# A change to a kernel

A Trainium2 kernel in Tile. Each change is traced through the code before it is run; then its result is given, and at the end why.

## The inputs

From the reference program:

~~~python
D_MODEL = 1024
BATCH = 1
SEQ = 256
DEPTH = 1
N_META = 16
BLOCK = 128
PAD_FRONT = BLOCK - N_META
N_HEADS = 8
QK_NOPE = 64
QK_ROPE = 32
V_DIM = 64
Q_LORA = 256
KV_LORA = 128
ROPE_THETA = 10000.0
ATTN_SCALE = (QK_NOPE + QK_ROPE) ** -0.5
ATTN_WIDTH = N_HEADS * V_DIM
CONV_DIM = 512
CONV_GROUPS = 8
CONV_W = 3
MIX_WIDTH = ATTN_WIDTH + CONV_DIM
IN_COLS = Q_LORA + KV_LORA + QK_ROPE + 3 * CONV_DIM
SPLITS = [Q_LORA, Q_LORA + KV_LORA, Q_LORA + KV_LORA + QK_ROPE,
          Q_LORA + KV_LORA + QK_ROPE + CONV_DIM, Q_LORA + KV_LORA + QK_ROPE + 2 * CONV_DIM]
N_GROUPS = 4
EXPERTS_PER_GROUP = 8
N_EXPERTS = N_GROUPS * EXPERTS_PER_GROUP
TOP_K = 2
D_FF = 256
EPS = 1e-6
NEG_INF = -1e30
CHUNK = 64
Q_BLOCK = 128
DA_HEADS = 4
DA_HEAD_DIM = 64
DA_V_DIM = 2 * DA_HEAD_DIM
DA_WIDTH = DA_HEADS * DA_V_DIM
ALIBI_MAX = 8.0
RET_HEADS = 4
RET_QK_DIM = 64
RET_V_DIM = 128
RET_WIDTH = RET_HEADS * RET_V_DIM
MIX_WIDTH_2 = DA_WIDTH + RET_WIDTH
DA_V_COLS = DA_WIDTH
def setup_inputs(seed=0):
    out = dict(first_inputs(seed))
    for name, value in second_inputs(seed + 1).items():
        if name != "x":
            out[name + "_2"] = value
    return out
def setup_inputs(seed=0):
    import zlib
    import numpy as np
    out = dict(_drawn_inputs(seed))
    spreads = {}
    factors = {'b_group_router': 3.972,
     'attn_norm_g_2': 2.908,
     'da_lambda_q2_2': 7.501,
     'da_lambda_k2_2': 5.629,
     'da_subln_g_2': 7.81,
     'ffn_norm_g_2': 3.974,
     'router_group_b_2': 8.0,
     'router_expert_b_2': 8.0,
     'final_norm_g_2': 8.045,
     'da_lambda_q1_2': 8.0}
    for name, (base, spread) in spreads.items():
        noise = np.random.default_rng([zlib.crc32(name.encode()), seed]).standard_normal(out[name].shape)
        drawn = base * np.exp(spread * noise) if base else spread * noise
        out[name] = __import__('jax').numpy.asarray(drawn.astype(out[name].dtype))
    for name, factor in factors.items():
        out[name] = (out[name] * factor).astype(out[name].dtype)
    return out
~~~

## The kernel

This version passes the check below. Parts that the changes do not touch are left out, as marked.

~~~python
import collections
import math
from contextlib import ExitStack
import numpy as np
import concourse.bass as bass
import concourse.tile as tile
from concourse import mybir
from concourse._compat import with_exitstack
F32 = mybir.dt.float32
F32R = mybir.dt.float32r
BF = mybir.dt.bfloat16
I32 = mybir.dt.int32
U32 = mybir.dt.uint32
AF = mybir.ActivationFunctionType
OP = mybir.AluOpType
AX = mybir.AxisListType
PSUM = bass.MemoryType.PSUM
D = 1024
T = 256
NM = 16
TA = T + NM
EPS = 1e-6
NEG = -1e30
NSLOT = 24
CH = 2048
ZA = 416
C = 64
def _consts():
    p = np.arange(128)
    c = {}
    c["ident"] = np.eye(128)
    c["iota"] = np.broadcast_to(np.arange(256), (128, 256))
    c["pslot"] = p[:, None] + 128.0 * np.arange(16)[None, :]
    c["goff"] = np.broadcast_to(256.0 * np.arange(8), (128, 8))
    c["eoff"] = np.broadcast_to(float(C) * np.arange(32), (128, 32))
    c["gid"] = np.broadcast_to(np.arange(32) // 8, (128, 32))
    c["before"] = (p[:, None] < p[None, :]).astype(float)
    tri = np.where(p[None, :] <= p[:, None], 0.0, NEG)
    c["mask"] = np.concatenate([np.zeros((128, 144)), tri], 1)
    c["freq"] = np.broadcast_to(
        (np.float32(1.0) / np.power(np.float32(10000.0), np.arange(0, 32, 2, dtype=np.float32) / np.float32(32))),
        (128, 16))
    c["mpos"] = (p - 16.0)[:, None]
    dist = np.abs(p[:, None] - p[None, :]).astype(float)
    dist = np.where(p[None, :] // 64 <= p[:, None] // 64, dist, 1e32)
    c["dist"] = np.concatenate([128.0 + p[:, None] - p[None, :], dist], 1)
    c["heads"] = (p[:, None] // 16 == np.arange(512)[None, :] // 64).astype(float)
    rel = np.arange(256)[None, :] - p[:, None]
    for h in range(4):
        g = math.log1p(-2.0 ** (-5.0 - h))
        c[f"dec{h}"] = np.where(rel >= 0, np.exp(g * np.maximum(rel, 0)), 0.0)
    return {k: np.ascontiguousarray(v, np.float32) for k, v in c.items()}
CONST_GROUPS = [["ident", "iota", "pslot", "goff", "eoff", "gid"], ["mask", "freq", "mpos", "before"],
                ["dist", "dec0", "dec1", "dec2", "dec3"], ["heads"]]
SMALL = [("qn", 2), ("kvn", 1), ("aon", 4), ("con", 4), ("cw", 12), ("pmn", 8), ("sub", 1),
         ("gn1", 8), ("an2", 8), ("gn2", 8), ("br1", 40), ("br2", 40)]
def _offsets(items):
    off, r = 0, {}
    for n, w in items:
        r[n] = (off, w)
        off += w
    return r, off
def layout(i):
# ... lines 64 to 77 left out
    o["wukv"] = ukv
    o["wo"] = kt(g("w_out")).reshape(128, 4, CH).transpose(1, 0, 2)
    o["sgu"] = np.concatenate([kt(g("w_sh_gate")), kt(g("w_sh_up"))], 2).reshape(128, 2, CH).transpose(1, 0, 2)
    o["sd"] = kt(g("w_sh_down")).reshape(128, 2048)
    def experts(wg, wu, wd, fw):
        kc = CH // (4 * fw)
        gu = np.concatenate([wg, wu], 2)
        gu = gu.reshape(16, 2, 8 // kc, kc, 128, 2 * fw).transpose(0, 2, 4, 3, 1, 5).reshape(16, 8 // kc, 128, CH)
        dn = wd.reshape(16, 2, fw // 256, 2, 128, 2, 512).transpose(0, 5, 2, 4, 3, 1, 6)
        return gu, dn.reshape(16, fw // 128, 128, CH)
    o["gu1"], o["dn1"] = experts(g("w_gate"), g("w_up"), g("w_down"), 256)
    o["gu2"], o["dn2"] = experts(g("expert_w_gate_2"), g("expert_w_up_2"), g("expert_w_down_2"), 512)
    w = kt(g("w_in_2"))
    nat = lambda a: w[:, :, a:a + 512].reshape(128, 2, CH).transpose(1, 0, 2)
    tr = lambda a: w[:, :, a:a + 512].reshape(128, 8, 2, 2, 128).transpose(2, 0, 3, 1, 4).reshape(2, 128, CH)
    o["wi2"] = np.stack([nat(2560), tr(0), tr(512), nat(1024), tr(1536), nat(2048)])
    o["wo2"] = kt(g("w_out_2")).reshape(128, 4, CH).transpose(1, 0, 2)
    o["wr"] = np.stack([np.concatenate([kt(g(a)), np.zeros((128, 8, 4), np.float32), kt(g(b))], 2).reshape(128, 320)
                        for a, b in (("w_group_router", "w_expert_router"),
                                     ("router_group_w_2", "router_expert_w_2"))])
    o["rows"] = np.stack([g("post_mix_norm"), g("pre_ffn_norm"), g("post_ffn_norm"), g("ffn_norm_g_2"),
                          f["final_norm_g_2"]])
    col = lambda v, n: v.reshape(n, 128).T
    row = lambda v: np.broadcast_to(v.reshape(1, -1), (128, v.size))
    pad = np.full((128, 4), NEG, np.float32)
    sm = {
        "qn": col(g("q_norm"), 2), "kvn": col(g("kv_norm"), 1), "aon": col(g("attn_out_norm"), 4),
        "con": col(g("conv_out_norm"), 4), "cw": g("conv_w").reshape(3, 4, 128).transpose(2, 1, 0).reshape(128, 12),
        "pmn": col(g("pre_mix_norm"), 8), "sub": col(g("da_subln_g_2"), 1),
        "gn1": col(g("pre_ffn_norm"), 8), "an2": col(g("attn_norm_g_2"), 8), "gn2": col(g("ffn_norm_g_2"), 8),
        "br1": np.concatenate([row(g("b_group_router")), pad, row(g("b_expert_router"))], 1),
        "br2": np.concatenate([row(g("router_group_b_2")), pad, row(g("router_expert_b_2"))], 1),
    }
    o["lam"] = np.concatenate([row(g(f"da_lambda_{n}_2")) for n in ("q1", "k1", "q2", "k2")], 1)
    o["small"] = np.concatenate([sm[n] for n, _ in SMALL], 1)
    cs = _consts()
    for n, grp in enumerate(CONST_GROUPS):
        o[f"c{n}"] = np.concatenate([cs[k] for k in grp], 1)
    return {k: np.ascontiguousarray(v) for k, v in o.items()}
class Builder:
    def __init__(self, ctx, tc, a, out):
        self.ctx, self.tc, self.nc, self.a, self.out = ctx, tc, tc.nc, a, out
        self.P = ctx.enter_context(tc.tile_pool(name="keep", bufs=1))
        self.S = ctx.enter_context(tc.tile_pool(name="slots", bufs=1))
        self.empty = collections.deque(range(NSLOT))
        self.held = {}
        self.T = ctx.enter_context(tc.tile_pool(name="temps", bufs=2))
        self.ps = ctx.enter_context(tc.tile_pool(name="banks", bufs=8, space=PSUM))
        cs = {k: v.shape[1] for k, v in _consts().items()}
        self.coff = [_offsets([(k, cs[k]) for k in grp]) for grp in CONST_GROUPS]
        self.soff, self.sn = _offsets(SMALL)
    def slot(self, shape, name, dt=F32):
        i = self.empty.popleft()
        t = self.S.tile(shape, dt, name=name, tag=f"s{i}")
        self.held[id(t)] = (i, t)
        return t
    def free(self, *tiles):
        for t in tiles:
            self.empty.append(self.held.pop(id(t))[0])
    def bank(self):
        return self.ps.tile([128, 512], F32, name="bank")
    def tmp(self, shape, name, dt=F32, bufs=1):
        return self.T.tile(shape, dt, name=name, bufs=bufs)
    def chunk(self, ap):
        t = self.slot([128, CH], "chunk")
        n = ap.shape[-1]
        self.nc.sync.dma_start(t[:, :n], ap)
        return t
    def const(self, t, n, eng):
        offs, w = self.coff[n]
        eng.dma_start(t[:, :w], self.a[f"c{n}"])
        return {k: t[:, o:o + w] for k, (o, w) in offs.items()}
    def rows(self, first, n):
        t = self.slot([128, n, D], "rows")
        r = self.a["rows"]
        self.nc.sync.dma_start(t, bass.AP(tensor=r.tensor, offset=r.offset + first * D, ap=[[0, 128], [D, n], [1, D]]))
        return t
    def rsqrt(self, v, n):
        r = self.tmp([128, 8], "rs", bufs=4)[:, :n]
        self.nc.gpsimd.tensor_tensor(r, v, self.mhalf[:, :n], op=OP.pow)
        return r
    def rms(self, ss, n, width):
        v = self.tmp([128, 8], "ms", bufs=3)
        self.nc.vector.tensor_scalar(v[:, :n], ss, 1.0 / width, EPS, op0=OP.mult, op1=OP.add)
        return self.rsqrt(v[:, :n], n)
    def sumsq(self, eng, out, x, j):
        if eng == "act":
            self.nc.scalar.activation(j, x, AF.Square, accum_out=out)
        else:
            self.nc.vector.scalar_tensor_tensor(j, x, 1.0, x, op0=OP.mult, op1=OP.mult, accum_out=out)
    def evac(self, n, out, in_, scale=None):
        if n % 2:
            if scale is None:
                self.nc.vector.tensor_copy(out, in_)
            else:
                self.nc.vector.tensor_scalar(out, in_, scale, None, op0=OP.mult)
        else:
            self.nc.scalar.activation(out, in_, AF.Copy, scale=1.0 if scale is None else scale)
    def setup(self):
        nc, P, a = self.nc, self.P, self.a
        self.h = P.tile([128, 2, D], F32, name="h")
# ... lines 179 to 182 left out
        self.k = self.const(P.tile([128, self.coff[0][1]], F32, name="const0"), 0, nc.scalar)
        self.small = P.tile([128, self.sn], F32, name="small")
        nc.scalar.dma_start(self.small, a["small"])
        self.pos = P.tile([128, 2], I32, name="pos")
        nc.scalar.dma_start(self.pos, a["pos"])
        self.s = {k: self.small[:, o:o + w] for k, (o, w) in self.soff.items()}
        self.bef = P.tile([128, 128], BF, name="bef")
        self.onesb = P.tile([128, 128], BF, name="onesb")
        self.ones = P.tile([128, 2], F32, name="ones")
        self.ehalf = P.tile([128, 32], BF, name="ehalf")
        self.GS = P.tile([128, 1024], F32R, name="GS")
        self.mhalf = P.tile([128, 8], F32, name="mhalf")
        nc.gpsimd.memset(self.mhalf, -0.5)
    def late_setup(self, before):
        nc = self.nc
        nc.gpsimd.tensor_copy(self.bef, before)
        nc.gpsimd.tensor_scalar(self.ehalf, self.k["eoff"], 1.0 / 128, None, op0=OP.mult)
        nc.gpsimd.memset(self.onesb, 1.0)
        nc.gpsimd.memset(self.ones, 1.0)
    def squares(self, ss, x, t, junk, halves=(0, 1)):
        for e in halves:
            sl = slice(e * 512, e * 512 + 512)
            self.sumsq("act", ss[:, t, e:e + 1], x[:, t, sl], junk[:, sl])
    def root(self, r, ss, t):
        V = self.nc.vector
        V.tensor_scalar(ss[:, t, 2:3], ss[:, t, 0:1], 1.0 / D, EPS, op0=OP.mult, op1=OP.add)
        V.scalar_tensor_tensor(ss[:, t, 3:4], ss[:, t, 1:2], 1.0 / D, ss[:, t, 2:3], op0=OP.mult, op1=OP.add)
        self.nc.gpsimd.tensor_tensor(r[:, t:t + 1], ss[:, t, 3:4], self.mhalf[:, 0:1], op=OP.pow)
    def norms(self):
        return self.tmp([128, 2, 4], "nss", bufs=3), self.tmp([128, 2], "nr", bufs=3)
    def spread(self, p, r, n=128):
        self.nc.tensor.transpose(p, r.to_broadcast([n, 128]), self.k["ident"][:n, :n])
    def mixer1(self):
        nc, a, s = self.nc, self.a, self.s
        V, A, PE = nc.vector, nc.scalar, nc.tensor
# ... lines 218 to 221 left out
        def sub(shape):
            n = int(np.prod(shape[1:]))
            v = gen[:shape[0], off[0]:off[0] + n]
            off[0] += n
            if len(shape) == 2:
                return v
            names = "abcd"[:len(shape) - 1]
            return v.rearrange(f"p ({' '.join(names)}) -> p {' '.join(names)}",
                               **{c: d for c, d in zip(names[1:], shape[2:])})
        self.late_setup(k1["before"])
        xT = [self.slot([128, 4, TA], "xT"), self.slot([128, 4, TA], "xT")]
# ... lines 233 to 239 left out
        xs = self.slot([128, 2, D], "xs")
        ss = sub([128, 4])
# ... lines 242 to 292 left out
        V.tensor_scalar(posf, posf, 16.0, None, op0=OP.add)
# ... lines 294 to 299 left out
        V.tensor_scalar(nn, nn, big, None, op0=OP.add)
# ... lines 301 to 314 left out
        def rope(dst, src, cosb, sinb, n):
            u = ru[:, :32 * n].rearrange("p (a b c) -> p a b c", b=2, c=16)
            v = rv[:, :32 * n].rearrange("p (a b c) -> p a b c", b=2, c=16)
            V.tensor_tensor(u, src, cosb, op=OP.mult)
            V.tensor_tensor(v, src, sinb, op=OP.mult)
            V.tensor_tensor(dst[:, :, 0], u[:, :, 0], v[:, :, 1], op=OP.subtract)
            V.tensor_tensor(dst[:, :, 1], u[:, :, 1], v[:, :, 0], op=OP.add)
# ... lines 322 to 325 left out
        def conv(i, done):
            for j in range(2):
                ck = self.chunk(a["wc"][2 * i + j])
                w = ck.rearrange("p (m k c) -> p m k c", m=2, k=8)
                for m in range(2):
                    p = bank()
                    for k in range(8):
                        PE.matmul(p[:, :258], w[:, m, k], x_(k, NM - 2, TA), start=k == 0, stop=k == 7)
                    done(2 * j + m, p[:, :258])
                self.free(ck)
# ... lines 336 to 405 left out
        scale = float(np.float32((64 + 32) ** -0.5))
        P0 = self.slot([128, 8, 144], "P0")
        P1 = [self.slot([128, 4, TA], "P1"), self.slot([128, 4, TA], "P1")]
        P = lambda t, j: P0[:, j] if t == 0 else P1[j // 4][:, j % 4]
# ... lines 410 to 431 left out
        mT = self.slot([128, 8, T], "mT")
        cw = s["cw"]
        y = mT[:, 4:8]
        def conv_done(m, p):
            V.tensor_scalar(y[:, m], u[:, m, 0:T], cw[:, 3 * m:3 * m + 1], None, op0=OP.mult)
            for j in (1, 2):
                V.scalar_tensor_tensor(y[:, m], u[:, m, j:j + T], cw[:, 3 * m + j:3 * m + j + 1], y[:, m],
                                       op0=OP.mult, op1=OP.add)
            V.tensor_tensor(y[:, m], p[:, 2:258], y[:, m], op=OP.mult)
            A.activation(u[:, m, 0:T], y[:, m], AF.Square)
            A.activation(y[:, m], y[:, m], AF.Copy, scale=s["con"][:, m:m + 1])
            t, e = divmod(m, 2)
            V.reciprocal(sm[:, t, 4 * e:4 * e + 4], sm[:, t, 4 * e:4 * e + 4])
            for j in range(4 * e, 4 * e + 4):
                V.tensor_scalar(P(t, j), P(t, j), sm[:, t, j:j + 1], None, op0=OP.mult)
        conv(2, conv_done)
        self.free(*xT)
        mix = self.slot([128, 2, D], "mix")
        tot = sub([128, T])
        ra = []
        def feat_tot(sq):
            V.tensor_reduce(tot, sq.rearrange("p k t -> p t k"), axis=AX.X, op=OP.add)
        def feat_rstd(r=None):
            p = bank()
            for t in range(2):
                PE.matmul(p[:, t:t + 1], tot[:, t * 128:t * 128 + 128], self.ones[:, 0:1], start=True, stop=True)
            if r is None:
                return self.rms(p[:, 0:2], 2, 512)
            q = sub([128, 2])
            V.tensor_tensor(q, r, r, op=OP.mult)
            V.tensor_tensor(q, p[:, 0:2], q, op=OP.mult)
            f = self.rms(q, 2, 512)
            V.tensor_tensor(f, f, r, op=OP.mult)
            return f
        def w_out(t, c, cks):
            pc = [bank(), bank()]
            for e in range(2):
                for k in range(4):
                    PE.matmul(pc[e], mT[:, 4 * c + k, t * 128:t * 128 + 128],
                              cks[k // 2][:, (k % 2) * D + e * 512:(k % 2) * D + e * 512 + 512],
                              start=k == 0, stop=k == 3)
                if c == 0 and t == 0 and e == 0:
                    ra.append(feat_rstd())
            return pc
        pT = self.slot([128, 2, 8, 128], "pT")
        sqa = self.slot([128, 4, T], "sqa")
        def turn_p(t):
            for e in range(2):
                hs = range(4 * e, 4 * e + 4)
                for kb in range(t + 1):
                    p = bank()
                    for j in hs:
                        PE.transpose(p[:, (j % 4) * 128:(j % 4) * 128 + 128],
                                     P(t, j)[:, NM + kb * 128:NM + kb * 128 + 128], id_)
                    self.evac(kb, pT[:, kb, 4 * e:4 * e + 4], p.rearrange("p (a b) -> p a b", b=128))
                src = P0[:, 4 * e:4 * e + 4, 0:NM] if t == 0 else P1[e][:, :, 0:NM]
                A.activation(pm[t][0][:, 64 * e:64 * e + 64].rearrange("p (h m) -> p h m", m=NM), src, AF.Copy)
            p = bank()
            PE.transpose(p[:, 0:128], pm[t][0], id_)
            self.evac(1, pm[t][1], p[:, 0:128])
        def attend(t):
            po = bank()
            for i in range(4):
                PE.matmul(po[:, i * 128:i * 128 + 128], vm[:, i * 128:i * 128 + 128], pm[t][1], start=True, stop=False)
                for e in range(2):
                    j = 2 * i + e
                    o = po[e * 64:e * 64 + 64, i * 128:i * 128 + 128]
                    for kb in range(t + 1):
                        PE.matmul(o, v[:, kb, j * 64:j * 64 + 64], pT[:, kb, j], start=False, stop=kb == t)
            pv = po.rearrange("p (m q) -> p m q", q=128)
            V.tensor_tensor(mT[:, 0:4, t * 128:t * 128 + 128], pv, s["aon"][:, :, None].to_broadcast([128, 4, 128]),
                            op=OP.mult)
            A.activation(sqa[:, :, t * 128:t * 128 + 128], pv, AF.Square)
        feat_tot(u[:, :, 0:T])
        turn_p(0)
        rc = feat_rstd(rx[:, 0:2])
        self.free(u)
        woc = [self.chunk(a["wo"][j]) for j in (2, 3)]
        def conv_out(t):
            for e, p in enumerate(w_out(t, 1, woc)):
                A.activation(mix[:, t, e * 512:e * 512 + 512], p, AF.Copy, scale=rc[:, t:t + 1])
        conv_out(0)
        attend(0)
        turn_p(1)
        self.free(P0, *P1)
        conv_out(1)
        self.free(*woc)
        attend(1)
        feat_tot(sqa)
        self.free(pT, v, cT)
        g1 = self.rows(0, 2)
        woa = [self.chunk(a["wo"][j]) for j in (0, 1)]
        pa = [w_out(t, 0, woa) for t in range(2)]
        self.free(*woa, gen, mT)
        moe = MoE(self, 1, g1[:, 1])
        ss, r = self.norms()
        def mixed(t):
            for e in range(2):
                me = mix[:, t, e * 512:e * 512 + 512]
                V.scalar_tensor_tensor(me, pa[t][e], ra[0][:, t:t + 1], me, op0=OP.mult, op1=OP.add)
            self.squares(ss, mix, t, moe.xg[:, t])
            self.root(r, ss, t)
            for e in range(2):
                sl = slice(e * 512, e * 512 + 512)
                V.tensor_tensor(mix[:, t, sl], mix[:, t, sl], g1[:, 0, sl], op=OP.mult)
            for e in range(2):
                sl = slice(e * 512, e * 512 + 512)
                V.scalar_tensor_tensor(h[:, t, sl], mix[:, t, sl], r[:, t:t + 1], h[:, t, sl], op0=OP.mult, op1=OP.add)
        mixed(0)
        moe.turn(0)
        moe.squares(0)
        mixed(1)
        moe.root(0)
        moe.logits(0)
        moe.shared_in(0)
        moe.pick(0)
        moe.turn(1)
        moe.squares(1)
        moe.root(1)
        moe.logits(1)
        moe.place(0)
        moe.shared_in(1)
        moe.pick(1)
        moe.split(0)
        moe.shared_act(0)
        moe.split(1)
        moe.shared_act(1)
        moe.shared_out(0)
        moe.place(1)
        moe.rest(1)
        moe.shared_out(1)
        self.free(mix, sqa, g1, moe.xg, moe.xT)
        return moe
    def between(self, moe):
        ss, r = self.norms()
        made = {}
        def after(e):
            if e == 0:
                made["rows"], made["xs"], made["junk"] = self.rows(2, 1), self.slot([128, 2, D], "xs"), self.slot(
                    [128, 2, D], "junk")
            sl = slice(e * 512, e * 512 + 512)
            for t in range(2):
                self.squares(ss, moe.acc, t, made["junk"][:, t], (e,))
                self.nc.vector.tensor_tensor(made["xs"][:, t, sl], moe.acc[:, t, sl], made["rows"][:, 0, sl], op=OP.mult)
        self.link = moe.acc, made, ss, r
        return after
    def mixer2(self):
        nc, a, s = self.nc, self.a, self.s
        V, A, PE = nc.vector, nc.scalar, nc.tensor
        id_, h, bank = self.k["ident"], self.h, self.bank
        acc, made, ss, r = self.link
        rows, xs, junk = made["rows"], made["xs"], made["junk"]
        xT = self.slot([128, 8, T], "xT")
        ss2, r2 = self.norms()
        for t in range(2):
            self.root(r, ss, t)
        for t in range(2):
            for e in range(2):
                sl = slice(e * 512, e * 512 + 512)
                V.scalar_tensor_tensor(h[:, t, sl], xs[:, t, sl], r[:, t:t + 1], h[:, t, sl], op0=OP.mult, op1=OP.add)
                p = bank()
                for k in range(4):
                    PE.transpose(p[:, k * 128:k * 128 + 128], h[:, t, e * 512 + k * 128:e * 512 + k * 128 + 128], id_)
                for k in range(4):
                    A.activation(xT[:, 4 * e + k, t * 128:t * 128 + 128], p[:, k * 128:k * 128 + 128], AF.Copy,
                                 scale=s["an2"][:, 4 * e + k:4 * e + k + 1])
        for t in range(2):
            self.squares(ss2, h, t, junk[:, t])
            self.root(r2, ss2, t)
        self.free(acc, rows, xs, junk)
        misc = self.slot([128, 2048], "misc2")
        qz = self.slot([128, 4, 2, T], "qz")
        qrz = self.slot([128, 2, 2, T], "qrz")
        for z in (qz, qrz):
            nc.gpsimd.memset(z[64:128, :, 0], 0.0)
            nc.gpsimd.memset(z[0:64, :, 1], 0.0)
        lam = self.tmp([128, 8], "lam")
        lj = misc[:, 0:64]
# ... lines 610 to 617 left out
        def nat(i, out, f):
            p = [bank(), bank()]
            w = [self.chunk(a["wi2"][i, j]) for j in range(2)]
            for t in range(2):
                for k in range(8):
                    PE.matmul(p[t], xT[:, k, t * 128:t * 128 + 128], w[k // 4][:, k % 4 * 512:k % 4 * 512 + 512],
                              start=k == 0, stop=k == 7)
                A.activation(out[:, t], p[t], f, scale=r2[:, t:t + 1])
            self.free(*w)
        def tra(i, done):
            for j in range(2):
                ck = self.chunk(a["wi2"][i, j])
                w = ck.rearrange("p (m k c) -> p m k c", m=2, k=8)
                for m in range(2):
                    p = bank()
                    for k in range(8):
                        PE.matmul(p[:, :T], w[:, m, k], xT[:, k], start=k == 0, stop=k == 7)
                    done(2 * j + m, p[:, :T])
                self.free(ck)
# ... lines 637 to 645 left out
        def put_q(m, p):
            for e in range(2):
                hf = slice(64 * e, 64 * e + 64)
                V.scalar_tensor_tensor(qz[hf, m, e], p[hf], 0.125, rb[hf], op0=OP.mult, op1=OP.mult)
# ... lines 650 to 654 left out
        P = [self.slot([128, 4, 2, 128], "P0"), self.slot([128, 2, 2, 256], "P1"), self.slot([128, 2, 2, 256], "P1")]
# ... lines 656 to 684 left out
        def put_r(m, p):
            if m < 2:
                for e in range(2):
                    hf = slice(64 * e, 64 * e + 64)
                    V.tensor_tensor(qrz[hf, m, e], p[hf], rb[hf], op=OP.mult)
            else:
                V.scalar_tensor_tensor(krT[:, m - 2], p, 0.125, rb, op0=OP.mult, op1=OP.mult)
        tra(4, put_r)
# ... lines 693 to 706 left out
        vr = self.slot([128, 2, 512], "vr")
        nat(5, vr, AF.Copy)
        self.free(xT)
        aT = [self.slot([128, 1, 4, 128], "aT0"), self.slot([128, 2, 4, 128], "aT1")]
        o = [self.slot([128, 2, 512], "o"), self.slot([128, 2, 512], "o")]
        mT = self.slot([128, 8, T], "mT")
        ssh = misc[:, 96:112].rearrange("p (c t j) -> p c t j", c=2, t=2)
        po = {}
        heads = lambda x: x.rearrange("p (j e) -> p j e", e=128)
        def normed(c, t):
            oc = o[c][:, t]
            A.activation(oc, po[c, t], AF.Square)
            V.tensor_reduce(ssh[:, c, t], heads(oc), axis=AX.X, op=OP.add)
            r = self.rms(ssh[:, c, t], 4, 128)
            V.tensor_tensor(heads(oc), heads(po[c, t]), r[:, :, None].to_broadcast([128, 4, 128]), op=OP.mult)
            if c:
                V.tensor_tensor(oc, oc, gs[:, t], op=OP.mult)
        def turned(c, t):
            p = bank()
            for j in range(4):
                PE.transpose(p[:, j * 128:j * 128 + 128], o[c][:, t, j * 128:j * 128 + 128], id_)
            A.activation(mT[:, 4 * c:4 * c + 4, t * 128:t * 128 + 128], p.rearrange("p (j q) -> p j q", q=128), AF.Copy,
                         scale=1.0 if c else lam[:, 5:6])
        for t in range(2):
            po[1, t] = bank()
            for j in range(4):
                sl = slice(j * 128, j * 128 + 128)
                PE.matmul(po[1, t][:, sl], s0[:, j, t * 128:t * 128 + 128], vr[:, 0, sl], start=True, stop=t == 0)
                if t:
                    PE.matmul(po[1, t][:, sl], s1[:, j], vr[:, 1, sl], start=False, stop=True)
            normed(1, t)
        for t in range(2):
            for kb in range(t + 1):
                p = bank()
                for j in range(4):
                    PE.transpose(p[:, j * 128:j * 128 + 128], pt(t, j)[:, 0, kb * 128:kb * 128 + 128], id_)
                A.activation(aT[t][:, kb], p.rearrange("p (j q) -> p j q", q=128), AF.Copy)
            po[0, t] = bank()
            for j in range(4):
                sl = slice(j * 128, j * 128 + 128)
                for kb in range(t + 1):
                    PE.matmul(po[0, t][:, sl], aT[t][:, kb, j], v[:, kb, sl], start=kb == 0, stop=kb == t)
            normed(0, t)
        self.free(*P, *aT, v, vr, s0, s1, gs, misc)
        rows = self.rows(3, 1)
        moe = MoE(self, 2, rows[:, 0])
        wo = {c: [self.chunk(a["wo2"][2 * c + j]) for j in range(2)] for c in (1, 0)}
        pw = {}
        def w_out(t, c, halves=(0, 1)):
            for e in halves:
                if c == 1:
                    pw[t, e] = bank()
                for k in range(4):
                    PE.matmul(pw[t, e], mT[:, 4 * c + k, t * 128:t * 128 + 128],
                              wo[c][k // 2][:, (k % 2) * D + e * 512:(k % 2) * D + e * 512 + 512],
                              start=c == 1 and k == 0, stop=c == 0 and k == 3)
        def added(t, e):
            he = h[:, t, e * 512:e * 512 + 512]
            V.tensor_tensor(he, he, pw[t, e], op=OP.add)
            moe.squares(t, (e,))
        turned(1, 0)
        turned(1, 1)
        w_out(0, 1)
        turned(0, 0)
        w_out(0, 0)
        turned(0, 1)
        added(0, 0)
        added(0, 1)
        w_out(1, 1)
        moe.turn(0)
        moe.root(0)
        w_out(1, 0, (0,))
        moe.logits(0)
        w_out(1, 0, (1,))
        self.free(*wo[1], *wo[0])
        moe.split(0)
        moe.pick(0)
        added(1, 0)
        added(1, 1)
        moe.turn(1)
        moe.root(1)
        moe.place(0)
        moe.logits(1)
        moe.split(1)
        moe.pick(1)
        moe.place(1)
        moe.rest(1)
        self.free(mT, rows, *o, moe.xg, moe.xT)
        return moe
    def ending(self):
        ss, r = self.norms()
        made = {}
        def after(e):
            if e == 0:
                made["rows"], made["out"] = self.rows(4, 1), self.slot([128, 2, D], "out")
            for t in range(2):
                self.squares(ss, self.h, t, made["out"][:, t], (e,))
        self.link = made, ss, r
        return after
    def final(self):
        nc, V = self.nc, self.nc.vector
        h = self.h
        made, ss, r = self.link
        grow, o = made["rows"][:, 0], made["out"]
        for t in range(2):
            self.root(r, ss, t)
        for t in range(2):
            for e in range(2):
                sl = slice(e * 512, e * 512 + 512)
                V.scalar_tensor_tensor(o[:, t, sl], h[:, t, sl], r[:, t:t + 1], grow[:, sl], op0=OP.mult, op1=OP.mult)
                (nc.sync, nc.scalar)[e].dma_start(self.out[t * 128:t * 128 + 128, sl], o[:, t, sl])
class MoE:
    def __init__(self, b, n, grow):
        self.b, self.n, self.grow = b, n, grow
        self.FW = 256 if n == 1 else 512
        self.FC = self.FW // 128
        self.xg = b.slot([128, 2, D], "xg")
        self.xhi = b.slot([128, 2, D], "xhi", F32R)
        self.xlo = b.slot([128, 2, D], "xlo", F32R)
        self.xT = b.slot([128, 8, T], "xT")
        misc = b.slot([128, 2048], "misc")
        self.misc = misc
        self.Rc, self.Wc, self.E = (misc[:, i * 512:i * 512 + 512] for i in range(3))
        self.off = 1536
        self.hids = b.slot([128, 4, 512], "hids")
        self.acc = b.slot([128, 2, D], "acc") if n == 1 else b.h
        self.wr = self.Wc[:, 0:320].rearrange("p (k c) -> p k c", c=40)
        b.nc.sync.dma_start(self.Wc[:, 0:320], b.a["wr"][n - 1])
        self.pl = b.bank()
        self.pr = b.bank()
        self.ss, self.r = b.norms()
        self.lg = self.part(2, 40)
        self.mk = self.part(32)
        self.el = self.part(32)
        self.M = self.part(2, 2, 32)
        self.ov = self.part(32)
        self.rank = self.part(2, 32)
        self.g8 = self.part(2, 8)
        self.top = self.part(2, 8)
        self.gi = self.part(8).bitcast(U32)
        self.idx = self.part(2, 8).bitcast(U32)
        self.Mb = self.part(2, 16).bitcast(BF)
        self.slot = self.part(2, 2)
        self.sgs = self.part(8, 2, 2)
        self.G = b.GS[:, 0:512].rearrange("p (t s) -> p t s", t=2)
        self.pg = {}
    def part(self, *shape):
        n = int(np.prod(shape))
        v = self.misc[:, self.off:self.off + n]
        self.off += n
        if len(shape) == 1:
            return v
        names = "abc"[:len(shape)]
        return v.rearrange(f"p ({' '.join(names)}) -> p {' '.join(names)}", **dict(zip(names[1:], shape[1:])))
    def squares(self, t, halves=(0, 1)):
        self.b.squares(self.ss, self.b.h, t, self.xhi[:, t], halves)
    def root(self, t):
        self.b.root(self.r, self.ss, t)
    def turn(self, t, halves=(0, 1)):
        b = self.b
        g = b.s[f"gn{self.n}"]
        for j in halves:
            p = b.bank()
            for k in range(4):
                b.nc.tensor.transpose(p[:, k * 128:k * 128 + 128],
                                      b.h[:, t, (4 * j + k) * 128:(4 * j + k) * 128 + 128], b.k["ident"])
            b.nc.vector.tensor_tensor(self.xT[:, 4 * j:4 * j + 4, t * 128:t * 128 + 128],
                                      p.rearrange("p (k t) -> p k t", t=128),
                                      g[:, 4 * j:4 * j + 4, None].to_broadcast([128, 4, 128]), op=OP.mult)
    def logits(self, t):
        b = self.b
        p = self.pl[:, t * 40:t * 40 + 40]
        for k in range(8):
            b.nc.tensor.matmul(p, self.xT[:, k, t * 128:t * 128 + 128], self.wr[:, k], start=k == 0, stop=k == 7)
        b.nc.vector.scalar_tensor_tensor(self.lg[:, t], p, self.r[:, t:t + 1], b.s[f"br{self.n}"],
                                         op0=OP.mult, op1=OP.add)
    def pick(self, t):
        b = self.b
        V, PE = b.nc.vector, b.nc.tensor
        lg, g8, gi, idx = self.lg[:, t], self.g8[:, t], self.gi, self.idx[:, t]
        V.max(g8, lg[:, 0:8])
        V.max_index(gi, g8, lg[:, 0:8])
        V.tensor_tensor(self.mk, b.k["gid"], gi[:, 0:1].to_broadcast([128, 32]), op=OP.not_equal)
        V.scalar_tensor_tensor(self.el, self.mk, NEG, lg[:, 8:40], op0=OP.mult, op1=OP.add)
        V.max(self.top[:, t], self.el)
        V.max_index(idx, self.top[:, t], self.el)
        V.tensor_tensor(self.M[:, t], b.k["iota"][:, None, 0:32].to_broadcast([128, 2, 32]),
                        idx[:, 0:2, None].to_broadcast([128, 2, 32]), op=OP.is_equal)
        V.tensor_tensor(self.Mb[:, t], self.M[:, t, 0], self.M[:, t, 1], op=OP.add)
        R = self.pr[:, t * 32:t * 32 + 32]
        PE.matmul(R, b.onesb, b.ehalf, start=True, stop=False)
        if t:
            PE.matmul(R, b.onesb, self.Mb[:, 0], start=False, stop=False)
        PE.matmul(R, b.bef, self.Mb[:, t], start=False, stop=True)
    def place(self, t):
        b = self.b
        V = b.nc.vector
        R = self.pr[:, t * 32:t * 32 + 32]
        V.scalar_tensor_tensor(self.ov, R, float(-C), b.k["eoff"], op0=OP.add, op1=OP.is_ge)
        V.scalar_tensor_tensor(self.ov, self.ov, 1e6, R, op0=OP.mult, op1=OP.add)
        for a in range(2):
            V.scalar_tensor_tensor(self.mk, self.M[:, t, a], 1.0, self.ov, op0=OP.mult, op1=OP.mult,
                                   accum_out=self.slot[:, t, a:a + 1])
        self.onehot(t, self.slot[:, t])
        V.tensor_tensor(self.rank[:, t], R, b.k["eoff"], op=OP.subtract)
    def onehot(self, t, s):
        V, io = self.b.nc.vector, self.b.k["iota"]
        E = self.E[:, t * 256:t * 256 + 256]
        V.tensor_scalar(E, io, s[:, 0:1], None, op0=OP.is_equal)
        V.scalar_tensor_tensor(self.G[:, t], io, s[:, 1:2], E, op0=OP.is_equal, op1=OP.add)
    def split(self, t):
        b = self.b
        for e in range(2):
            sl = slice(e * 512, e * 512 + 512)
            b.nc.gpsimd.tensor_tensor(self.xg[:, t, sl], b.h[:, t, sl], self.grow[:, sl], op=OP.mult)
        for e in range(2):
            sl = slice(e * 512, e * 512 + 512)
            x, hi, lo = self.xg[:, t, sl], self.xhi[:, t, sl], self.xlo[:, t, sl]
            if t == 0:
                b.nc.scalar.activation(x, x, AF.Copy, scale=self.r[:, t:t + 1])
                b.nc.scalar.activation(hi, x, AF.Copy)
                b.nc.gpsimd.tensor_tensor(lo, x, hi.bitcast(F32), op=OP.subtract)
            else:
                b.nc.scalar.activation(hi, x, AF.Copy, scale=self.r[:, t:t + 1])
    def rest(self, t):
        b = self.b
        for e in range(2):
            sl = slice(e * 512, e * 512 + 512)
            b.nc.vector.scalar_tensor_tensor(self.xlo[:, t, sl], self.xg[:, t, sl], self.r[:, t:t + 1],
                                             self.xhi[:, t, sl].bitcast(F32), op0=OP.mult, op1=OP.subtract)
    def shared_in(self, t):
        b = self.b
        if t == 0:
            self.sgu = [b.chunk(b.a["sgu"][j]) for j in range(2)]
        self.pg[t] = b.bank()
        for k in range(8):
            b.nc.tensor.matmul(self.pg[t], self.xT[:, k, t * 128:t * 128 + 128],
                               self.sgu[k // 4][:, (k % 4) * 512:(k % 4) * 512 + 512], start=k == 0, stop=k == 7)
        if t:
            b.free(*self.sgu)
    def shared_act(self, t):
        b = self.b
        hs, r = self.hids[:, t, 0:256], self.r[:, t:t + 1]
        b.nc.scalar.activation(hs, self.pg[t][:, 0:256], AF.Silu, scale=r)
        b.nc.vector.scalar_tensor_tensor(hs, self.pg[t][:, 256:512], r, hs, op0=OP.mult, op1=OP.mult)
    def shared_out(self, t):
        b = self.b
        hs, hT = self.hids[:, t, 0:256], self.hids[:, t, 256:512]
        if t == 0:
            self.sdn = b.chunk(b.a["sd"])
        p = b.bank()
        for f in range(2):
            b.nc.tensor.transpose(p[:, f * 128:f * 128 + 128], hs[:, f * 128:f * 128 + 128], b.k["ident"])
        b.nc.scalar.activation(hT, p[:, 0:256], AF.Copy)
        for e in range(2):
            p = b.bank()
            for f in range(2):
                b.nc.tensor.matmul(p, hT[:, f * 128:f * 128 + 128],
                                   self.sdn[:, f * D + e * 512:f * D + e * 512 + 512], start=f == 0, stop=f == 1)
            b.nc.scalar.activation(self.acc[:, t, e * 512:e * 512 + 512], p, AF.Copy)
        if t:
            b.free(self.sdn)
    def weights(self):
        b = self.b
        V, A, PE = b.nc.vector, b.nc.scalar, b.nc.tensor
        for t in range(2):
            PE.matmul(self.pr[:, 64:96], b.onesb, self.Mb[:, t], start=t == 0, stop=t == 1)
        V.tensor_tensor(self.sgs, self.slot[:, None].to_broadcast([128, 8, 2, 2]),
                        b.k["goff"][:, :, None, None].to_broadcast([128, 8, 2, 2]), op=OP.subtract)
        cnt = b.tmp([128, 1], "cnt")
        V.tensor_reduce(cnt, self.pr[:, 64:96], axis=AX.X, op=OP.max)
# ... lines 978 to 983 left out
        V.tensor_scalar(ngm, self.g8[:, :, 0], -1.0, None, op0=OP.mult)
        V.tensor_tensor(dv, self.top[:, :, 1], self.top[:, :, 0], op=OP.subtract)
        A.activation(ev, dv, AF.Exp)
        for t in range(2):
            A.activation(eq[:, t], self.lg[:, t, 0:4], AF.Exp, bias=ngm[:, t:t + 1], accum_out=gs[:, t:t + 1])
        V.tensor_tensor(gw, gs, ev, op=OP.mult)
        V.tensor_tensor(gw, gs, gw, op=OP.add)
# ... lines 991 to 993 left out
    def run(self, after):
        b, n = self.b, self.n
        nc, tc, a = b.nc, b.tc, b.a
        V, A, PE = nc.vector, nc.scalar, nc.tensor
        id_, kc, bank, tmp = b.k["ident"], b.k, b.bank, b.tmp
        FW, FC = self.FW, self.FC
        gu_d, dn_d = a[f"gu{n}"], a[f"dn{n}"]
        kpc = CH // (4 * FW)
        xhi, xlo, hids, acc, G = self.xhi, self.xlo, self.hids, self.acc, self.G
        Rc, Wc, E, M, rank, slot = self.Rc, self.Wc, self.E, self.M, self.rank, self.slot
        def slots(again):
# ... lines 1005 to 1008 left out
            if again:
                V.tensor_scalar(b1, rank, 0.0, 1e6, op0=OP.is_lt, op1=OP.mult)
                V.tensor_tensor(b0, b0, b1, op=OP.add)
            V.tensor_tensor(b0, b0, kc["eoff"][:, None, :].to_broadcast([128, 2, 32]), op=OP.add)
            V.tensor_tensor(prod, M, b0[:, :, None, :].to_broadcast([128, 2, 2, 32]), op=OP.mult)
            V.tensor_reduce(slot, prod, axis=AX.X, op=OP.add)
            V.tensor_tensor(self.sgs, slot[:, None].to_broadcast([128, 8, 2, 2]),
                            kc["goff"][:, :, None, None].to_broadcast([128, 8, 2, 2]), op=OP.subtract)
        def slot_rows(src, dst):
            p = bank()
            for t in range(2):
                for e in range(2):
                    b.spread(p[:, e * T + t * 128:e * T + t * 128 + 128], src[:, t, e:e + 1])
            A.activation(dst, p, AF.Copy)
        def onehot(g):
            for t in range(2):
                self.onehot(t, self.sgs[:, g, t])
        def gather():
            xe = b.slot([128, 8, 256], "xe")
            for j in range(4):
                p = bank()
                for k in (2 * j, 2 * j + 1):
                    o = p[:, (k % 2) * 256:(k % 2) * 256 + 256]
                    for x in (xhi, xlo):
                        for t in range(2):
                            PE.matmul(o, x[:, t, k * 128:k * 128 + 128], G[:, t], start=t == 0 and x is xhi,
                                      stop=t == 1 and x is xlo)
                b.evac(j, xe[:, 2 * j:2 * j + 2], p.rearrange("p (a b) -> p a b", b=256))
            return xe
        def gate_up(xe, pair, load, done):
            g = [bank() for _ in range(FW // 256)]
            pp = pair % 2
            for k in range(8):
                if k % kpc == 0:
                    ck = load(gu_d[pair, k // kpc])
                    c = ck.rearrange("p (k e f) -> p k e f", e=2, f=2 * FW)
                for i in range(FW // 256):
                    for e in range(2):
                        PE.matmul(g[i][e * 64:e * 64 + 64],
                                  xe[:, k, pp * 128 + e * 64:pp * 128 + e * 64 + 64],
                                  c[:, k % kpc, e, i * 512:i * 512 + 512], start=k == 0, stop=k == 7)
                if k % kpc == kpc - 1:
                    done(ck)
            hid = hids[:, pp, :FW]
            up = g[0][:, 256:512] if FW == 256 else g[1]
            A.activation(hid, g[0][:, :FW], AF.Silu)
            V.tensor_tensor(hid, hid, up, op=OP.mult)
            return hid
        def hid_t(hid, pair):
            hT = hids[:, 2 + pair % 2, :FW]
            p = bank()
            for f in range(FC):
                PE.transpose(p[:, f * 128:f * 128 + 128], hid[:, f * 128:f * 128 + 128], id_)
            A.activation(hT, p[:, :FW], AF.Copy)
            return hT
        def down(pair, hT, load, done, first=None):
            S = b.GS[:, 512 + (pair % 2) * 256:768 + (pair % 2) * 256]
# ... lines 1066 to 1071 left out
            for i in range(2):
                y = bank()
                for q in range(FC // 2):
                    ck = load(dn_d[pair, i * (FC // 2) + q])
                    if first and i and q == FC // 2 - 1:
                        first(S, ys)
# ... lines 1078 to 1083 left out
                    done(ck)
                A.activation(ys[:, 0, i], y, AF.Copy, scale=wc)
                V.scalar_tensor_tensor(ys[:, 1, i], y, wc, ys[:, 0, i].bitcast(F32), op0=OP.mult, op1=OP.subtract)
            return S, ys
        def scatter(S, ys, halves=(0, 1)):
            for e in halves:
                for t in range(2):
                    p = bank()
                    for i in range(2):
                        PE.matmul(p, S[:, t * 128:t * 128 + 128], ys[:, i, e], start=i == 0, stop=i == 1)
                    o = acc[:, t, e * 512:e * 512 + 512]
                    V.tensor_tensor(o, o, p, op=OP.add)
                if e:
                    b.free(ys)
        def experts(load, done, main=False):
            xe = {0: gather()}
            if main:
                self.weights()
            hT = None
            for p in range(16):
                g = p // 2
                if p % 2 == 0 and g < 7:
                    onehot(g + 1)
                hid = gate_up(xe[g], p, load, done)
                if p == 0 and main:
                    slot_rows(slot, Rc)
# ... lines 1110 to 1122 left out
        def overflow():
# ... lines 1124 to 1127 left out
            loads = [0]
            def load_over(ap):
                t = ov[loads[0] % 2]
                loads[0] += 1
                nc.gpsimd.dma_start(t, ap)
                return t
# ... lines 1134 to 1151 left out
        def first(S, ys):
            scatter(S, ys, (0,))
            after(0)
# ... lines 1155 to 1163 left out
    moe = b.mixer1()
# ... lines 1165 to 1167 left out
    moe = b.mixer2()
# ... lines 1169 to 1175 left out
def store(self):
    self.nc.scalar.dma_start(self.out.rearrange("(t p) d -> p t d", p=128), self.h)
Builder.store = store
def kernel(**inputs):
# ... lines 1180 to 1183 left out
    for name, v in layout(inputs).items():
        arrays[f"in_{name}_dram"] = v
        a[name] = nc.dram_tensor(f"in_{name}_dram", v.shape, mybir.dt.from_np(v.dtype), kind="ExternalInput").ap()
    out = nc.dram_tensor("out_0_dram", (T, D), F32, kind="ExternalOutput").ap()
# ... lines 1188 to 1192 left out
~~~

## The check

Each version is built for the chip and then run in the instruction-level simulator with its race detector on. The run must end, and the outputs must be finite and agree with the reference within bounds. A version can fail by a data race, a semaphore race, a deadlock, NaN or inf, wrong values, a read of memory that it has not written, or a refusal by the build. The simulator fills memory that was never written with NaN and refuses most reads of bytes that still belong to an earlier tile. Tile gives a tile its slot at its first write; tiles of one tag take their slots in the order in which the code first writes them, while other ready work may be reordered; a deadlock over slots is found when the kernel is built.

## Change 1, to the kernel above

~~~diff
--- before.py
+++ after.py
@@ -95,8 +95,7 @@
     o["wr"] = np.stack([np.concatenate([kt(g(a)), np.zeros((128, 8, 4), np.float32), kt(g(b))], 2).reshape(128, 320)
                         for a, b in (("w_group_router", "w_expert_router"),
                                      ("router_group_w_2", "router_expert_w_2"))])
-    o["rows"] = np.stack([g("post_mix_norm"), g("pre_ffn_norm"), g("post_ffn_norm"), g("ffn_norm_g_2"),
-                          f["final_norm_g_2"]])
+    o["rows"] = np.stack([g("post_mix_norm"), g("post_ffn_norm"), f["final_norm_g_2"]])
     col = lambda v, n: v.reshape(n, 128).T
     row = lambda v: np.broadcast_to(v.reshape(1, -1), (128, v.size))
     pad = np.full((128, 4), NEG, np.float32)
@@ -121,6 +120,7 @@
         self.S = ctx.enter_context(tc.tile_pool(name="slots", bufs=1))
         self.empty = collections.deque(range(NSLOT))
         self.held = {}
+        self.ready = collections.deque()
         self.T = ctx.enter_context(tc.tile_pool(name="temps", bufs=2))
         self.ps = ctx.enter_context(tc.tile_pool(name="banks", bufs=8, space=PSUM))
         cs = {k: v.shape[1] for k, v in _consts().items()}
@@ -138,7 +138,11 @@
         return self.ps.tile([128, 512], F32, name="bank")
     def tmp(self, shape, name, dt=F32, bufs=1):
         return self.T.tile(shape, dt, name=name, bufs=bufs)
+    def ahead(self, *aps):
+        self.ready.extend([self.load(ap) for ap in aps])
     def chunk(self, ap):
+        return self.ready.popleft() if self.ready else self.load(ap)
+    def load(self, ap):
         t = self.slot([128, CH], "chunk")
         n = ap.shape[-1]
         self.nc.sync.dma_start(t[:, :n], ap)
@@ -519,17 +523,17 @@
         attend(1)
         feat_tot(sqa)
         self.free(pT, v, cT)
-        g1 = self.rows(0, 2)
+        g1 = self.rows(0, 1)
         woa = [self.chunk(a["wo"][j]) for j in (0, 1)]
         pa = [w_out(t, 0, woa) for t in range(2)]
         self.free(*woa, gen, mT)
-        moe = MoE(self, 1, g1[:, 1])
+        moe = MoE(self, 1)
         ss, r = self.norms()
         def mixed(t):
             for e in range(2):
                 me = mix[:, t, e * 512:e * 512 + 512]
                 V.scalar_tensor_tensor(me, pa[t][e], ra[0][:, t:t + 1], me, op0=OP.mult, op1=OP.add)
-            self.squares(ss, mix, t, moe.xg[:, t])
+            self.squares(ss, mix, t, moe.xhi[:, t])
             self.root(r, ss, t)
             for e in range(2):
                 sl = slice(e * 512, e * 512 + 512)
@@ -541,6 +545,7 @@
         moe.turn(0)
         moe.squares(0)
         mixed(1)
+        self.free(sqa, mix, g1)
         moe.root(0)
         moe.logits(0)
         moe.shared_in(0)
@@ -551,6 +556,7 @@
         moe.logits(1)
         moe.place(0)
         moe.shared_in(1)
+        self.free(moe.xT)
         moe.pick(1)
         moe.split(0)
         moe.shared_act(0)
@@ -558,16 +564,16 @@
         moe.shared_act(1)
         moe.shared_out(0)
         moe.place(1)
+        moe.rest(0)
         moe.rest(1)
         moe.shared_out(1)
-        self.free(mix, sqa, g1, moe.xg, moe.xT)
         return moe
     def between(self, moe):
         ss, r = self.norms()
         made = {}
         def after(e):
             if e == 0:
-                made["rows"], made["xs"], made["junk"] = self.rows(2, 1), self.slot([128, 2, D], "xs"), self.slot(
+                made["rows"], made["xs"], made["junk"] = self.rows(1, 1), self.slot([128, 2, D], "xs"), self.slot(
                     [128, 2, D], "junk")
             sl = slice(e * 512, e * 512 + 512)
             for t in range(2):
@@ -748,8 +754,7 @@
                     PE.matmul(po[0, t][:, sl], aT[t][:, kb, j], v[:, kb, sl], start=kb == 0, stop=kb == t)
             normed(0, t)
         self.free(*P, *aT, v, vr, s0, s1, gs, misc)
-        rows = self.rows(3, 1)
-        moe = MoE(self, 2, rows[:, 0])
+        moe = MoE(self, 2)
         wo = {c: [self.chunk(a["wo2"][2 * c + j]) for j in range(2)] for c in (1, 0)}
         pw = {}
         def w_out(t, c, halves=(0, 1)):
@@ -770,6 +775,7 @@
         turned(0, 0)
         w_out(0, 0)
         turned(0, 1)
+        self.free(*o)
         added(0, 0)
         added(0, 1)
         w_out(1, 1)
@@ -778,7 +784,7 @@
         w_out(1, 0, (0,))
         moe.logits(0)
         w_out(1, 0, (1,))
-        self.free(*wo[1], *wo[0])
+        self.free(*wo[1], *wo[0], mT)
         moe.split(0)
         moe.pick(0)
         added(1, 0)
@@ -786,19 +792,20 @@
         moe.turn(1)
         moe.root(1)
         moe.place(0)
+        moe.rest(0)
         moe.logits(1)
         moe.split(1)
         moe.pick(1)
         moe.place(1)
         moe.rest(1)
-        self.free(mT, rows, *o, moe.xg, moe.xT)
+        self.free(moe.xT)
         return moe
     def ending(self):
         ss, r = self.norms()
         made = {}
         def after(e):
             if e == 0:
-                made["rows"], made["out"] = self.rows(4, 1), self.slot([128, 2, D], "out")
+                made["rows"], made["out"] = self.rows(2, 1), self.slot([128, 2, D], "out")
             for t in range(2):
                 self.squares(ss, self.h, t, made["out"][:, t], (e,))
         self.link = made, ss, r
@@ -816,11 +823,10 @@
                 V.scalar_tensor_tensor(o[:, t, sl], h[:, t, sl], r[:, t:t + 1], grow[:, sl], op0=OP.mult, op1=OP.mult)
                 (nc.sync, nc.scalar)[e].dma_start(self.out[t * 128:t * 128 + 128, sl], o[:, t, sl])
 class MoE:
-    def __init__(self, b, n, grow):
-        self.b, self.n, self.grow = b, n, grow
+    def __init__(self, b, n):
+        self.b, self.n = b, n
         self.FW = 256 if n == 1 else 512
         self.FC = self.FW // 128
-        self.xg = b.slot([128, 2, D], "xg")
         self.xhi = b.slot([128, 2, D], "xhi", F32R)
         self.xlo = b.slot([128, 2, D], "xlo", F32R)
         self.xT = b.slot([128, 8, T], "xT")
@@ -918,21 +924,12 @@
         b = self.b
         for e in range(2):
             sl = slice(e * 512, e * 512 + 512)
-            b.nc.gpsimd.tensor_tensor(self.xg[:, t, sl], b.h[:, t, sl], self.grow[:, sl], op=OP.mult)
-        for e in range(2):
-            sl = slice(e * 512, e * 512 + 512)
-            x, hi, lo = self.xg[:, t, sl], self.xhi[:, t, sl], self.xlo[:, t, sl]
-            if t == 0:
-                b.nc.scalar.activation(x, x, AF.Copy, scale=self.r[:, t:t + 1])
-                b.nc.scalar.activation(hi, x, AF.Copy)
-                b.nc.gpsimd.tensor_tensor(lo, x, hi.bitcast(F32), op=OP.subtract)
-            else:
-                b.nc.scalar.activation(hi, x, AF.Copy, scale=self.r[:, t:t + 1])
+            b.nc.scalar.activation(self.xhi[:, t, sl], b.h[:, t, sl], AF.Copy, scale=self.r[:, t:t + 1])
     def rest(self, t):
         b = self.b
         for e in range(2):
             sl = slice(e * 512, e * 512 + 512)
-            b.nc.vector.scalar_tensor_tensor(self.xlo[:, t, sl], self.xg[:, t, sl], self.r[:, t:t + 1],
+            b.nc.vector.scalar_tensor_tensor(self.xlo[:, t, sl], b.h[:, t, sl], self.r[:, t:t + 1],
                                              self.xhi[:, t, sl].bitcast(F32), op0=OP.mult, op1=OP.subtract)
     def shared_in(self, t):
         b = self.b
@@ -1033,7 +1030,13 @@
                         for t in range(2):
                             PE.matmul(o, x[:, t, k * 128:k * 128 + 128], G[:, t], start=t == 0 and x is xhi,
                                       stop=t == 1 and x is xlo)
-                b.evac(j, xe[:, 2 * j:2 * j + 2], p.rearrange("p (a b) -> p a b", b=256))
+                gain = b.s[f"gn{n}"][:, 2 * j:2 * j + 2]
+                if j % 2:
+                    V.tensor_tensor(xe[:, 2 * j:2 * j + 2], p.rearrange("p (a b) -> p a b", b=256),
+                                    gain[:, :, None].to_broadcast([128, 2, 256]), op=OP.mult)
+                else:
+                    for k in range(2):
+                        A.activation(xe[:, 2 * j + k], p[:, k * 256:k * 256 + 256], AF.Copy, scale=gain[:, k:k + 1])
             return xe
         def gate_up(xe, pair, load, done):
             g = [bank() for _ in range(FW // 256)]
~~~

### Trace

1. Hunks in order.
- Layout: `o["rows"]` shrinks from 5 rows to 3: post_mix, post_ffn, final.
- Builder: a `ready` deque is added; `chunk` pops it if non-empty and otherwise calls the new `load`; `ahead` is defined.
- mixer1: `rows(0, 1)`, `MoE(self, 1)`, the junk of the squares moves from `xg` to `xhi`, `free(sqa, mix, g1)` and `free(moe.xT)` move up, `rest(0)` is added.
- between: `rows(1, 1)`.
- mixer2: the `rows` tile is gone, `free(*o)` and `mT` are freed earlier, `rest(0)` is added.
- ending: `rows(2, 1)`.
- MoE: the `xg` slot is gone; `split` writes `xhi` from `b.h`; `rest` reads `b.h`; `gather` multiplies by the `gn` columns while emptying PSUM.

2. Row indices. `rows(first, n)` reads from offset `first * D`. The new stack has 0 = post_mix_norm (read as `g1[:, 0, sl]`), 1 = post_ffn_norm (old 2) and 2 = final_norm_g_2 (old 4). The highest access ends at 3·1024 elements, exactly the new tensor. The array and its declaration both come from `layout(inputs).items()` with `v.shape`. No printed `rows` call retains an old index.

3. `chunk` and `ahead`. Does any call fill `ready`? No printed line calls `ahead`, so `self.ready` stays empty and `chunk` takes `self.load(ap)`, whose body is the old one with the same tile name and the same sync queue. If an unseen line calls `ahead`, that cannot be judged here. None of the diff's hunks adds such a call.

4. Early frees in mixer1. Is anything read after its free? `sqa`'s last read is `feat_tot(sqa)`, before `woa`. `mix` and `g1` are read only inside `mixed`, whose second call precedes the free. `ra[0]` is a `tmp`, not part of `sqa`. `xT` is read by `logits` and `shared_in`; both t = 1 calls precede `self.free(moe.xT)`. `shared_act` reads `pg`, and `shared_out` reads `hids`. The old final free line is removed, so no tile is popped from `held` twice.

5. Early frees in mixer2. `o` is read by `turned`; the order is (1,0), (1,1), (0,0), (0,1), then `free(*o)`. `mT` is read by `w_out`, last in `w_out(1, 0, (1,))`, before its free. `added` reads `pw` and `h`. `moe.turn(1)` and `logits(1)` use `moe.xT`, freed at the end. These hold.

6. Slots. Every allocation pops a number whose earlier owner was freed after its last use in code, so program order satisfies the slot waits. One tile fewer is held per MoE (`xg`), `rows` goes too in mixer2, and other frees come sooner, so `empty` cannot run shorter in the printed part. Could the changed rotation alter slot size? The tag maximum is 2048 fp32, 8192 bytes, for `chunk`, `xhi`, `misc`, `hids`, `acc` and `xT` of the MoE; no printed slot tile exceeds it, so 24 slots take at most 196608 bytes. The many expert chunks rotate through the free slots while the held MoE tiles are already 8192, so the passing version already reached that ceiling. No growth follows.

7. `xhi` as junk. In mixer1 `mixed(0)` writes `xhi[:, 0]` on ScalarE, then `moe.squares(0)` writes it too, then `split(0)` writes the real value. For t = 1 the order is `mixed(1)`, `squares(1)`, `split(1)`. In mixer2 `added(0, e)` precedes `split(0)`, and `added(1, e)` touches only `xhi[:, 1]`, before `split(1)`. No junk write follows a real one for the same t. The F32R junk destination is what `MoE.squares` already used.

8. `split` and `rest`. Who writes `xlo[:, 0]`, formerly written by GpSimd in `split(0)`? Now `rest(0)`: in mixer1 after `place(1)`, in mixer2 after `place(0)`, both after `split(0)`. `rest(1)` covers t = 1. So all of `xhi` and `xlo` is written before `gather`. Is `self.r[:, t]` ready? `root(t)` precedes `split(t)` in both mixers.

9. Does `h` still hold the right value at `rest`? In mixer1 `h[:, t]` is last changed in `mixed(t)`; the accumulator is the separate `acc` slot. In mixer2 `acc` is `b.h`, so scatters change `h`, but they lie in `run`, after both `rest` calls, and `gather` (a repeat in overflow included) reads `xhi`, `xlo` and `G`, not `h`. The tile dependency tracker orders the later writes of `h` behind these reads.

10. The gain in `gather`. `xe[:, k]` has partition = feature within chunk k. `gn1` is `col(g("pre_ffn_norm"), 8)`, i.e. [p, k] = value k·128 + p; `gn2` is ffn_norm_g_2, old row 3. For j = 0, k = 0, 1: `gain` is columns 0:2, and the activations scale PSUM columns 0:256 and 256:512 by `gain[:, 0:1]` and `gain[:, 1:2]`. For j = 1: columns 2:4, VectorE, output [128, 2, 256]. For j = 3: columns 6:8, the last of the 8. The gain commutes with the one-hot sum over tokens, so h·r·g arrives as before; empty slots stay 0.

11. Legality. The VectorE multiply has one PSUM input and one SBUF input; the Trainium skill's PSUM page allows at most one tensor input from PSUM. The broadcast form is that of `turn`. ScalarE reads PSUM and takes a [128,1] scale. Inside `gather`, `n` is `run`'s closure value 1 or 2; the inner `k` is reused only after the matmul loop. Both readers for a j are the same engine, and Tile releases the bank after them.

12. Precision. `hi` is h·r rounded to F32R on ScalarE; `lo` is VectorE's h·r minus `hi`. Any rounding of `hi` is recovered by `lo`, as `rest(1)` did. Scaling afterwards in fp32 adds one rounding, far below what routing or bounds need; router logits use `xT` and are untouched.

13. Removed waits. The GpSimd work on `xg` and its dependents disappears; all consumers of `xhi` and `xlo` have new tracked producers. `logits`, `pick` and the bank allocation order stay as they were.

14. Weighing. Body, down, experts, kernel, layout, mixer1, mixer2, overflow, run, setup, slots and weights are partly unseen; a leftover use of `xg` there is the residual risk, though it was freed before `run`. The riskiest new access is `gather`'s `gain`, closed by `col(g("pre_ffn_norm"), 8)` and its slice `2 * j:2 * j + 2`; next is `xlo[:, 0]`, closed by `moe.rest(0)`. No fault was found, so the forecast is that the version passes.

Verdict before the run: it passes the check (chance of passing: 90 in 100).

### Result

The version passed the check.

## Why change 1 passed

A near version read memory that it had not written, or went out of bounds:

~~~text
RuntimeError: Attempt to read data for sbuf tensor xlo_725 (id: 59) accessed memory that's potentially conflicting with
  - qT_391 (line 131, id: 39)
~~~

From that version to this one:

~~~diff
--- before.py
+++ after.py
@@ -565,4 +565,5 @@
         moe.shared_out(0)
         moe.place(1)
+        moe.rest(0)
         moe.rest(1)
         moe.shared_out(1)
@@ -792,4 +793,5 @@
         moe.root(1)
         moe.place(0)
+        moe.rest(0)
         moe.logits(1)
         moe.split(1)
~~~

The easiest place to break was `xlo[:, 0]`. Before the change `split(0)` wrote it on GpSimd with `op=OP.subtract`; that line is gone, and the new `split` writes only `xhi`. `gather` still runs `for x in (xhi, xlo)` and `for t in range(2)`, so TensorE reads both halves.

The added `moe.rest(0)` calls, one in each mixer, close this: each comes after `split(0)` and before the `MoE` is returned, and writes both 512-column halves of `xlo[:, 0]` from `b.h`, `r` and `xhi`.

The near version lacked exactly those two calls. There `rest(1)` gave the tile its slot by writing `xlo[:, 1]`, while the bytes of `xlo[:, 0]` kept their earlier owner. The message says so: the read of `xlo_725` is "potentially conflicting with" `qT_391`. It does not name the reading instruction or the MoE; likely it is the first MoE's `gather`, the second being hidden behind that stop (not run).

The rule, most reads of bytes still belonging to an earlier tile are refused, is the checker's, and the message shows it for this read; that `rest(0)` is the only printed writer comes from the code. The other risk, the gain, holds because `gn1` and `gn2` are `[p, k]` columns matching `xe[:, k]`.

On a chip. No chip run of this version is shown, and a pass in the simulator leaves that open.

The trace in hindsight. The forecast was right. Step 8 decided it: it asked who writes `xlo[:, 0]` after `split` lost its subtract, and answered with `rest(0)` after `split(0)` in both mixers. The near version's failure confirms that this was the vital line. Recounted: rows end at 3·1024; 24 slots of 8192 bytes make 196608; for j = 3 the gain columns are 6:8. Step 3 rests on no unseen line calling `ahead`, step 9's repeat of `gather` in overflow on left-out lines, and step 14 leaves open an unseen use of `xg`. The pass settles that nothing in the left-out parts breaks the check.

To carry over. When a change removes the instruction that wrote one half of a tile, list every later reader of that half and find its new writer, in each caller; a write to the other half claims the slot but does not fill it.
